# A change to a kernel

A Trainium2 kernel in raw Bass. Each change is traced through the code before it is run; then its result is given, and at the end why.

## The inputs

From the reference program:

~~~python
D_MODEL = 1024
BATCH = 1
SEQ = 256
DEPTH = 2
CHUNK = 64
N_MIXERS = 2
N_A_LAYERS = (DEPTH + 1) // 2
N_B_LAYERS = DEPTH // 2
EPS = 1e-6
RET_HEADS = 4
RET_QK_DIM = D_MODEL // RET_HEADS
RET_V_DIM = 2 * RET_QK_DIM
RET_V_WIDTH = RET_HEADS * RET_V_DIM
RET_IN_WIDTH = 2 * D_MODEL + 2 * RET_V_WIDTH
ROPE_BASE = 10000.0
SGU_BLOCK = 128
SGU_GROUPS = 8
SGU_FFN = 6 * D_MODEL
SGU_HALF = SGU_FFN // 2
SGU_GROUP_DIM = SGU_HALF // SGU_GROUPS
PEER_HEADS = 8
PEER_NKEYS = 128
PEER_EXPERTS = PEER_NKEYS * PEER_NKEYS
PEER_KEY_DIM = 256
PEER_HALF = PEER_KEY_DIM // 2
PEER_TOPK = 16
PEER_TOKEN_BLOCK = 128
DEPTH_2 = 1
MEM_LEN = 256
ATT_WIDTH = D_MODEL // 2
HEAD_DIM = 64
N_ATT_HEADS = ATT_WIDTH // HEAD_DIM
CONV_WIDTH = D_MODEL - ATT_WIDTH
CONV_K = 3
DILATED_PATTERNS = ((128, 1), (512, 4), (2048, 16))
N_MEM_HEADS = 4
MEM_HEAD_DIM = D_MODEL // N_MEM_HEADS
D_FF = 4 * D_MODEL
NORM_EPS = 1e-6
NEG_INF = -1e30
IN_COLS = 3 * ATT_WIDTH + 3 * CONV_WIDTH
def setup_inputs(seed=0):
    out = dict(first_inputs(seed))
    for name, value in second_inputs(seed + 1).items():
        if name != "x":
            out[name + "_2"] = value
    return out
def setup_inputs(seed=0):
    import zlib
    import numpy as np
    out = dict(_drawn_inputs(seed))
    spreads = {}
    factors = {'sgu_b_in': 4.619,
     'sgu_ln_g': 4.043,
     'sgu_ln_b': 7.774,
     'g_mix_2': 3.757,
     'g_attn_out_2': 8.0,
     'g_conv_out_2': 8.0,
     'g_xattn_2': 8.0,
     'g_mem_2': 8.0,
     'g_mlp_2': 4.993,
     'g_final_2': 2.736}
    for name, (base, spread) in spreads.items():
        noise = np.random.default_rng([zlib.crc32(name.encode()), seed]).standard_normal(out[name].shape)
        drawn = base * np.exp(spread * noise) if base else spread * noise
        out[name] = __import__('jax').numpy.asarray(drawn.astype(out[name].dtype))
    for name, factor in factors.items():
        out[name] = (out[name] * factor).astype(out[name].dtype)
    return out
~~~

## The kernel

This version passes the check below. Parts that the changes do not touch are left out, as marked.

~~~python
# ... lines 1 to 3 stand in the diff
from concourse import mybir
F32 = mybir.dt.float32
F32R = mybir.dt.float32r
BF16 = mybir.dt.bfloat16
I32 = mybir.dt.int32
U32 = mybir.dt.uint32
ALU = mybir.AluOpType
ACT = mybir.ActivationFunctionType
AX_X = mybir.AxisListType.X
P = 128
D = 1024
S = 256
TT = S // P
KD = D // P
# ... lines 18 to 25 left out
PEER_HEADS = 8
TOPK = 16
NKEYS = 128
EXPERTS = NKEYS * NKEYS
PICKS = PEER_HEADS * TOPK
# ... lines 31 to 37 left out
RH = 4
BN = 512
BK = 4
ROW_SLOTS = 10
DOTS = 16
DIAGS = 4
# ... lines 44 to 49 stand in the diff
PI_SAFE = 3.1415925
NORM = {0: 0, 1: 1, 2: 2, 3: 3, 6: 4, 4: 5, 5: 6, 7: 7, 8: 8, 9: 9}
def matrices(w):
    out = [(("ada", l), w["ada_w"][l], 8, range(12)) for l in range(2)]
    out += [(("ret_in",), w["ret_w_in"][0], 8, range(12)), (("ret_out",), w["ret_w_out"][0], 16, range(2)),
            (("query", 0), w["peer_w_query"][0], 8, range(4)),
            (("sgu_v",), w["sgu_w_in"][0], 8, range(6, 12)), (("sgu_u",), w["sgu_w_in"][0], 8, range(6)),
            (("sgu_out",), w["sgu_w_out"][0], 24, range(2)),
            (("query", 1), w["peer_w_query"][1], 8, range(4)),
# ... lines 59 to 61 left out
            (("down",), w["w_down_2"], 32, range(2))]
    return out
def k_order(mat, kt):
# ... lines 65 to 79 stand in the diff
def sums_in_order():
    out = [("ada", l, c) for l in range(2) for c in range(12)]
    out += [("ret_in", c) for c in range(12)] + [("ret_y", h) for h in range(RET_HEADS)] + [("ret_out", c) for c in range(2)]
    out += [("query", 0, c) for c in range(4)] + [("peer", 0, t) for t in range(TT)]
    out += [("sgu_v", c) for c in range(6)] + [("sgu_u", c) for c in range(6)] + [("sgu_out", c) for c in range(2)]
    out += [("query", 1, c) for c in range(4)] + [("peer", 1, t) for t in range(TT)]
# ... lines 86 to 91 left out
def small_in_order():
    def turned(n):
        return [("hT", n, t, g) for t in range(TT) for g in range(2)]
# ... lines 95 to 104 stand in the diff
    out += turned(5) + [("attT", 0)]
    for h in range(HEADS):
        out += [("atto", h)] + ([("attT", h + 1)] if h + 1 < HEADS else []) + ([("conv_sq",)] if h == CONV_AT else [])
# ... lines 108 to 112 left out
def two_blocks(nc, w, out):
    MATS = matrices(w)
    blocks, first_block_of = [], {}
    for name, ap, kt, ns in MATS:
        for n in ns:
            first_block_of[name + (n,)] = len(blocks)
            for kb in k_order(name, kt):
                blocks.append(ap[kb * BK * P:(kb + 1) * BK * P, n * BN:(n + 1) * BN].rearrange("(k p) n -> p k n", p=P))
# ... lines 121 to 123 left out
    for (name, _, kt, ns) in MATS:
        for n in ns:
            label = name + (n - 6 if name == ("sgu_v",) else n,)
            last = first_block_of[name + (n,)] + kt // BK - 1
            ends_sum[last] = ("kv", n + 1) if name == ("mem_kv",) else ("sum", SUM[label] + 1)
# ... lines 129 to 135 stand in the diff
        def sb(name, shape, dt=F32):
            return ctx.enter_context(nc.sbuf_tensor(name, shape, dt))
        def sem(name):
# ... lines 139 to 142 left out
        ring = sb("ring", [P, R, BK, BN])
# ... lines 144 to 146 left out
        ring_low = nc.alloc_sbuf_tensor_at("ring_low", [P, R, BK, BN], F32R, offset=ring_base)
        high_base = (nc.sbuf_base + 31) // 32 * 32
        ring_high = sb("ring_high", [P, RH, BK, BN], F32R)
# ... lines 150 to 166 left out
        hT_high, hT_low = at("hT_high", 0, KD, S, dt=F32R), at("hT_low", 2048, KD, S, dt=F32R)
        hT = (hT_high, hT_low)
        m_row, m_gain = at("m_row", 0, 2, 6, D), at("m_gain", 16384, 4, D)
        c_high, c_low, c_full = at("c_high", 12288, KD, P, dt=F32R), at("c_low", 13312, KD, P, dt=F32R), at("c_full", 14336, KD, P)
        r_qT, r_kT = at("r_qT", 4096, KD, S), at("r_kT", 6144, KD, S)
# ... lines 172 to 175 left out
        r_turn, r_int = at("r_turn", 23552, S), at("r_int", 23808, S, dt=I32)
        r_pos, r_ang = at("r_pos", 24064, S, dt=I32), at("r_ang", 24320, S)
        p_s, p_qT, p_keysT = at("p_s", 4096, TT, 2048), at("p_qT", 18432, 2, 4, S), at("p_keysT", 20480, 16, P)
# ... lines 179 to 185 stand in the diff
        p_posf = at("p_posf", 22848, 2, TOPK)
        p_cand, p_best, p_at = at("p_cand", 22880, TOPK, TOPK), at("p_best", 23136, TOPK), at("p_at", 23152, TOPK, dt=U32)
        p_ij, p_ijf, p_eq = at("p_ij", 23168, 2, TOPK, dt=U32), at("p_ijf", 23200, 2, TOPK), at("p_eq", 23232, 2, 256)
        p_i, p_ef, p_d, p_e = (at("p_i", 23744, 2, TOPK), at("p_ef", 23776, TOPK), at("p_d", 23792, TOPK),
                               at("p_e", 23808, TOPK))
        p_idx, p_gate = at("p_idx", 23824, PICKS, dt=I32), at("p_gate", 23952, PICKS)
        p_z, p_dot, p_act, p_w = at("p_z", 24080, 8), at("p_dot", 24088, DOTS), at("p_act", 24104, DOTS), at("p_w", 24120, DOTS)
        p_iota, p_diag = at("p_iota", 24136, TOPK), at("p_diag", 24160, DIAGS, P)
# ... lines 194 to 198 left out
        m_h = nc.alloc_sbuf_tensor_at("m_h", [P, TT, D], F32, offset=mod_base)[:]
        m_kT = nc.alloc_sbuf_tensor_at("m_kT", [P, KD, S], F32, offset=mod_base + 8192)[:]
        m_v = nc.alloc_sbuf_tensor_at("m_v", [P, TT, D], F32, offset=mod_base)[:]
        m_row_gain = nc.alloc_sbuf_tensor_at("m_row_gain", [P, D], F32, offset=mod_base + 8192)[:]
# ... lines 203 to 206 left out
        b_mT = (at("b_m_high", 12296, KD, S, dt=F32R), at("b_m_low", 14344, KD, S, dt=F32R))
# ... lines 208 to 210 left out
        n_qT, n_p, n_pT = at("n_qT", 6144, KD, S), at("n_p", 8192, 2, TT, S), at("n_pT", 9216, 2, TT, S)
        n_oT = (at("n_o_high", 10240, KD, S, dt=F32R), at("n_o_low", 12288, KD, S, dt=F32R))
# ... lines 213 to 240 left out
        uv_in = [sem(f"uv_in{i}") for i in range(ROW_SLOTS)]
# ... lines 242 to 254 left out
        def own(eng, step):
            count, pending = [0], {}
            def did(ins, signal=step, value=None):
                if signal is step:
# ... lines 259 to 262 left out
            def settle():
                for signal, value in pending.values():
                    eng.wait_ge(signal, value)
                pending.clear()
            return did, settle
        def wait_block_free(eng, old):
            if old in ends_sum:
                which, value = ends_sum[old]
                eng.wait_ge(kv_ready if which == "kv" else sum_ready, value)
            else:
                eng.wait_ge(w_used, old + 1 - sum(e <= old for e in ends_sum))
        def block_after(mat, n):
            return min(mat_ends[mat + (n,)][0] + 2, limit - 1)
# ... lines 276 to 287 left out
        loads = [0] * ROW_SLOTS
        for l in range(2):
            for s in range(TT * PICKS):
                loads[SLOT[l][s]] += 1
                landed[l, s] = (uv_in[SLOT[l][s]], 16 * loads[SLOT[l][s]])
# ... lines 293 to 295 left out
        def _(sp):
            with nc.allow_non_contiguous_dma(reason="one vector of 1024"):
                sp.dma_start(col[:, 0:KD], w["c"][0].rearrange("(k p) -> p k", p=P)).then_inc(c_in, 16)
            for i in range(limit):
# ... lines 300 to 312 left out
        def _(pool):
            def load_gain(n, row):
                if n >= 2:
                    pool.wait_ge(gain_used, n - 1)
                pool.dma_start(gain[:, n % 2, :], bc(row, [P, D])).then_inc(gain_in[n % 2], 16)
            def gathers(l):
# ... lines 319 to 332 stand in the diff
                G = nc.gpsimd
                did, settle = own(pool, pool_step)
                pool.wait_ge(conv_in_ready, 1)
# ... lines 336 to 349 left out
            experts = w["peer_uv"].rearrange("l e a d -> (l e) (a d)")
# ... lines 351 to 367 left out
            pool.wait_ge(dot_ready, 2 * TT * PICKS)
            rows = (w["norm_final"], w["g_mix_2"], w["g_xattn_2"], w["g_mlp_2"], w["g_final_2"])
            for n, row in enumerate(rows):
                if n == 4:
                    convolution()
                load_gain(n, row.rearrange("(a d) -> a d", a=1))
        @block.tensor
        def _(pe):
            def open_sum(name):
                i = SUM[name]
                if i >= 3:
                    pe.wait_ge(sum_taken[i % 3], i // 3)
# ... lines 380 to 383 left out
            def split(i):
                pe.wait_ge(w_low, i + 1)
                return ring_high[:, high_at[i]], ring_low[:, i % R]
            def tile_of(lhs, k, t):
                return lhs[:, t, k, :] if len(lhs.shape) == 4 else lhs[:, k, t * P:(t + 1) * P]
            def rows_product(name, mat, n, lhs, kt, before=None):
                open_sum(name)
                acc = sum_of(name)
                order = k_order(mat, kt)
                for step, kb in enumerate(order):
                    if before:
                        before(kb)
                    high, low = split(first_block_of[mat + (n,)] + step)
                    for t in range(TT):
                        for k in range(BK):
                            kk = kb * BK + k
                            a_high, a_low = tile_of(lhs[0], kk, t), tile_of(lhs[1], kk, t)
                            for j, (a, b) in enumerate(((a_high, high), (a_high, low), (a_low, high))):
                                mm = nc.tensor.matmul(acc[:, t, :], a, b[:, k, :],
# ... lines 403 to 412 stand in the diff
                    high, low = split(i)
                    for nt in range(4):
                        for k in range(BK):
                            kk = kb * BK + k
                            n_tile = slice(nt * P, (nt + 1) * P)
                            for j, (a, b) in enumerate(((high, rhs[0]), (high, rhs[1]), (low, rhs[0]))):
                                mm = nc.tensor.matmul(acc[:, nt // 2, nt % 2 * S:(nt % 2 + 1) * S], a[:, k, n_tile], b[:, kk, :],
                                                      start=(kk == 0 and nt % 2 == 0 and j == 0), stop=(kk == kt - 1 and j == 2),
                                                      skip_group_check=True)
                    mm.then_inc(sum_ready if kb == kt // BK - 1 else w_used, 1)
            def turn_rows(n, h):
                for t in range(TT):
                    pe.wait_ge(h_ready, TT * NORM[n] + t + 1)
                    for g in range(2):
                        name = ("hT", n, t, g)
                        open_small(name)
                        for k in range(4):
                            mm = nc.tensor.transpose(small_of(name)[:, k * P:(k + 1) * P],
                                                     h[:, t, (4 * g + k) * P:(4 * g + k + 1) * P], ident[:])
                        mm.then_inc(small_ready, 1)
            def parts_of_hT(n):
                def wait(kb):
                    for t in range(TT):
                        pe.wait_ge(*taken_small(("hT", n, t, kb)))
                return wait
            def wait_hT(n):
                for t in range(TT):
                    for g in range(2):
                        pe.wait_ge(*taken_small(("hT", n, t, g)))
            def retention():
                for c in range(4):
                    columns_product(("ret_in", c), ("ret_in",), c, hT, before=parts_of_hT(0))
                for c in range(4, 12):
                    rows_product(("ret_in", c), ("ret_in",), c, hT, KD)
# ... lines 447 to 459 left out
                for h in range(RET_HEADS):
# ... lines 461 to 463 left out
                    open_sum(name)
# ... lines 465 to 479 left out
                def next_head(kb):
                    if kb + 1 < RET_HEADS:
                        turn_head(kb + 1)
                    for b in (2 * kb, 2 * kb + 1):
# ... lines 484 to 487 left out
            def peer(l):
                n = 1 + 2 * l
                turn_rows(n, p_h)
                def scores(c):
                    pe.wait_ge(keys_in, 16 * (l + 1))
                    pe.wait_ge(*taken_sum(("query", l, c)))
                    for t in range(TT):
                        name = ("scores", l, c, t)
                        open_small(name)
                        for q in range(4):
                            mm = nc.tensor.matmul(small_of(name)[:, q * P:(q + 1) * P], p_qT[:, c % 2, q, t * P:(t + 1) * P],
                                                  p_keysT[:, 4 * c + q, :], start=True, stop=True)
                        mm.then_inc(small_ready, 1)
# ... lines 501 to 517 stand in the diff
                    acc = sum_of(name)
# ... lines 519 to 526 stand in the diff
                        mm.then_inc(uv_used, 1)
                    if h == PEER_HEADS - 1:
                        pe.wait_ge(uv_used, (l * TT + t + 1) * PICKS)
                        pe.sem_inc(sum_ready, 1)
            def memory_block(c, kb):
                if c == 0 and kb == 0:
                    wait_hT(6)
                    last = max(i for i in SUM.values() if i < SUM[("peer", 1, 0)] and i % 3 == kv_pair)
                    pe.wait_ge(sum_taken[kv_pair], last // 3 + 1)
                if c and kb == 0:
                    pe.wait_ge(kv_taken, c)
                acc = pair[kv_pair]
                high, low = split(first_block_of[("mem_kv", c)] + kb)
                for k in range(BK):
                    kk = kb * BK + k
                    if c < 2:
                        for nt in range(4):
                            n_tile = slice(nt * P, (nt + 1) * P)
                            for j, (a, b) in enumerate(((high, hT[0]), (high, hT[1]), (low, hT[0]))):
                                mm = nc.tensor.matmul(acc[:, nt // 2, nt % 2 * S:(nt % 2 + 1) * S], a[:, k, n_tile], b[:, kk, :],
                                                      start=(kk == 0 and nt % 2 == 0 and j == 0), stop=(kk == KD - 1 and j == 2),
                                                      skip_group_check=True)
                    else:
                        for t in range(TT):
                            a_high, a_low = tile_of(hT[0], kk, t), tile_of(hT[1], kk, t)
                            for j, (a, b) in enumerate(((a_high, high), (a_high, low), (a_low, high))):
                                mm = nc.tensor.matmul(acc[:, t, :], a, b[:, k, :], start=(kk == 0 and j == 0),
                                                      stop=(kk == KD - 1 and j == 2))
                mm.then_inc(kv_ready if kb == 1 else w_used, 1)
            def sgu():
                turn_rows(2, s_h)
                for c in range(6):
                    rows_product(("sgu_v", c), ("sgu_v",), 6 + c, hT, KD, parts_of_hT(2))
# ... lines 560 to 574 left out
                for c in range(6):
                    columns_product(("sgu_u", c), ("sgu_u",), c, hT)
# ... lines 577 to 587 left out
                def mix_next(kb):
                    for b in (2 * kb + 2, 2 * kb + 3):
                        if b < CU // 2:
                            mix(b)
                    pe.wait_ge(us_done, 2 * kb + 2)
# ... lines 593 to 596 left out
            def softmax_turned(tag, h, blocks_of):
                name = (tag + "T", h)
                open_small(name)
                for q, src in enumerate(blocks_of):
                    mm = nc.tensor.transpose(small_of(name)[:, q * P:(q + 1) * P], src, ident[:])
                mm.then_inc(small_ready, 1)
            def hybrid():
                pe.wait_ge(kv_taken, 4)
                turn_rows(5, b_h)
                def att_scores(h):
                    name = ("att", h)
                    open_sum(name)
# ... lines 609 to 627 left out
                columns_product(("w_in", 0), ("w_in",), 0, hT, before=parts_of_hT(5))
                columns_product(("w_in", 1), ("w_in",), 1, hT)
                rows_product(("w_in", 2), ("w_in",), 2, hT, KD)
# ... lines 631 to 633 left out
                columns_product(("w_in", 4), ("w_in",), 4, hT)
                att_scores(1)
                att_turn(0)
                columns_product(("w_in", 5), ("w_in",), 5, hT)
                pe.wait_ge(*taken_sum(("w_in", 2)))
                for h in range(HEADS):
# ... lines 640 to 644 left out
                    if h == 0:
                        columns_product(("w_in", 3), ("w_in",), 3, hT)
# ... lines 647 to 652 left out
                def halves(kb):
                    if kb == 1:
# ... lines 655 to 665 left out
                rows_product(("w_out", 0), ("w_out",), 0, b_mT, KD, halves)
                rows_product(("w_out", 1), ("w_out",), 1, b_mT, KD)
            def memory():
                turn_rows(7, b_h)
                def scores(h):
                    name = ("matt", h)
                    open_sum(name)
                    acc = sum_of(name)
                    for t in range(TT):
                        for e in range(2):
                            mm = nc.tensor.matmul(acc[:, t, 0:S], n_qT[:, 2 * h + e, t * P:(t + 1) * P],
                                                  m_kT[:, 2 * h + e, :], start=(e == 0), stop=(e == 1))
                    mm.then_inc(sum_ready, 1)
# ... lines 679 to 691 left out
                def later_heads(kb):
                    if kb == 0:
# ... lines 694 to 700 left out
                columns_product(("q_mem", 0), ("q_mem",), 0, hT, before=parts_of_hT(7))
# ... lines 702 to 716 left out
            def mlp():
# ... lines 718 to 720 left out
                for c in range(2):
                    rows_product(("down", c), ("down",), c, f_a, 32, lambda kb: pe.wait_ge(a_low, kb + 1))
            pe.wait_ge(c_ready, 2)
            for l in range(2):
                for c in range(12):
# ... lines 726 to 730 left out
                    for kb in range(2):
# ... lines 732 to 738 left out
                        mm.then_inc(sum_ready if kb == 1 else w_used, 1)
# ... lines 740 to 748 left out
        def _(dve):
# ... lines 750 to 753 left out
            def lows(upto):
                while split_blocks[0] <= upto:
                    i = split_blocks[0]
                    dve.wait_ge(w_high, i + 1)
                    did(V.tensor_tensor(ring_low[:, i % R], ring[:, i % R], ring_high[:, high_at[i]].bitcast(F32), ALU.subtract),
                        w_low, i + 1)
                    split_blocks[0] += 1
# ... lines 761 to 765 left out
            def lows_hT(n):
                for t in range(TT):
                    for g in range(2):
                        name = ("hT", n, t, g)
                        part = (slice(None), slice(4 * g, 4 * g + 4), slice(t * P, (t + 1) * P))
                        low_of(hT_low[part], hT_high[part], small_of(name)[:, :].rearrange("p (k t) -> p k t", t=P), name)
            def norm(n, src, dst, scale, shift=None, gain_row=None, tmp=None):
                i = NORM[n]
                tmp = dst if tmp is None else tmp
                settle()
                if n == 6:
                    dve.wait_ge(mem_in, 16)
                    dve.wait_ge(mem_gain_in, 16)
                dve.sem_inc(x_ready, 1)
                if gain_row is not None:
                    dve.wait_ge(gain_in[gain_row % 2], 16 * (gain_row // 2 + 1))
                if n != 6:
                    for t in range(TT):
                        did(V.tensor_tensor(tmp[:, t, :], src[:, t, :], scale, ALU.mult))
                    settle()
                if gain_row is not None:
                    dve.sem_inc(gain_used, 1)
                dve.wait_ge(root_ready, i + 1)
                did(V.reciprocal(rstd[:], root[:]))
                settle()
                for t in range(TT):
                    if n == 6:
                        ins = V.scalar_tensor_tensor(out=dst[:, t, :], in0=src[:, t, :], scalar=rstd[:, t:t + 1], in1=scale,
                                                     op0=ALU.mult, op1=ALU.mult)
                    elif shift is None:
                        ins = V.tensor_scalar(dst[:, t, :], tmp[:, t, :], rstd[:, t:t + 1], None, ALU.mult)
                    else:
                        ins = V.scalar_tensor_tensor(out=dst[:, t, :], in0=tmp[:, t, :], scalar=rstd[:, t:t + 1], in1=shift,
                                                     op0=ALU.mult, op1=ALU.add)
                    did(ins, h_ready, TT * i + t + 1)
            def add_product(name, c, tmp, gate=None):
# ... lines 802 to 804 left out
                if gate is None:
# ... lines 806 to 814 left out
            def modulations():
# ... lines 816 to 818 left out
                for l in range(2):
                    flat = m_row[0:1, l].rearrange("p a d -> p (a d)")
                    for c in range(12):
                        name = ("ada", l, c)
                        lows(block_after(("ada", l), c))
# ... lines 824 to 826 left out
                        if l == 1 and c == 7:
                            dve.wait_ge(x_in, 16)
                            dve.wait_ge(mod_in[0], 16)
                            norm(0, x, r_h, mod[:, 0, 1, :], mod[:, 0, 0, :])
                            lows(block_after(("ada", l), 8))
                            lows_hT(0)
                    settle()
                    dve.wait_ge(m_gain_in, 64)
                    for j, part in enumerate((1, 4)):
                        did(V.scalar_tensor_tensor(out=m_row[0:1, l, part, :], in0=m_row[0:1, l, part, :], scalar=1.0,
# ... lines 837 to 839 left out
            def rotary_tables():
# ... lines 841 to 849 left out
                for part in (TWO_PI_1, TWO_PI_2, TWO_PI_3):
                    did(V.scalar_tensor_tensor(out=r_ang, in0=r_turn, scalar=-part, in1=r_ang, op0=ALU.mult, op1=ALU.add))
# ... lines 852 to 877 left out
            def retention():
                for c in range(12):
                    lows(block_after(("ret_in",), c))
# ... lines 881 to 916 left out
                for c in range(2):
                    lows(block_after(("ret_out",), c))
                    add_product(("ret_out", c), c, r_tmp[:, :, :], mod[:, 0, 2, :])
                sublayer_done()
            def choose(l, i, step):
                t, h = divmod(i, PEER_HEADS)
                unit = l * UNITS + i
                sq = [P, TOPK, TOPK]
                cand = p_cand.rearrange("p a b -> p (a b)")
                rows = [p_s[:, t, h * 256 + p * P:h * 256 + (p + 1) * P] for p in range(2)]
                eqs = [p_eq[:, p, :].rearrange("p (a b) -> p a b", b=TOPK) for p in range(2)]
                chose_before()
                if step == 0:
                    dve.wait_ge(*taken_small(("scores", l, h // 2, t)))
# ... lines 931 to 972 left out
                elif step == 15:
                    chose(V.tensor_reduce(p_i.rearrange("p a b -> p (a b)"), p_eq.rearrange("p a (b c) -> p (a b) c", c=TOPK), AX_X, ALU.add))
                    chose(V.tensor_scalar(p_gate[:, h * TOPK:(h + 1) * TOPK], p_e, p_z[:, 1:2], None, ALU.mult))
                    chose_before()
                    chose(V.tensor_scalar(p_ef, p_i[:, 0, :], float(NKEYS), float(l * EXPERTS), ALU.mult, ALU.add))
                    chose_before()
                    chose(V.tensor_tensor(p_idx[:, h * TOPK:(h + 1) * TOPK], p_ef, p_i[:, 1, :], ALU.add), idx_ready, unit + 1)
# ... lines 980 to 986 stand in the diff
                n = 1 + 2 * l
# ... lines 988 to 1005 stand in the diff
                        late = LEAD + 2
                        if i == 0 and k < STEPS // 2:
                            choose(l, 1, 2 * k)
                            choose(l, 1, 2 * k + 1)
                        if 0 < i < UNITS - 1 and k < late:
# ... lines 1011 to 1020 stand in the diff
                sublayer_done()
            def add_experts(l, t):
# ... lines 1023 to 1033 left out
            def sgu():
                did(V.memset(s_wsT[CHUNK:P, :, 0:CHUNK], 0.0), ws_zero, 1)
                dve.wait_ge(mod_in[0], 32)
                norm(2, x, s_h, mod[:, 0, 1, :], mod[:, 0, 0, :])
                lows_hT(2)
                dve.wait_ge(sgu_in, 16 * 6)
                for c in range(6):
                    name = ("sgu_v", c)
                    lows(block_after(("sgu_v",), 6 + c))
# ... lines 1043 to 1048 left out
                lows(block_after(("sgu_u",), 0))
# ... lines 1050 to 1053 left out
                lows(block_after(("sgu_u",), 1))
# ... lines 1055 to 1059 left out
                lows(block_after(("sgu_u",), 2))
# ... lines 1061 to 1064 left out
                lows(block_after(("sgu_u",), 3))
                did(V.tensor_scalar(ms[:], hs[:, 4:6], 1.0 / HALF, EPS, ALU.mult, ALU.add), v_ms, 1)
                lows(block_after(("sgu_u",), 4))
# ... lines 1068 to 1072 left out
                lows(block_after(("sgu_u",), 5))
                for b in range(CU // 2):
# ... lines 1075 to 1096 left out
                    if b >= 2 and b % 2 == 0:
                        lows(first_block_of[("sgu_out", 0)] + b // 2 + 1)
                us_low(CU // 2 - 1)
                for c in range(2):
                    lows(block_after(("sgu_out",), c))
                    add_product(("sgu_out", c), c, s_vbias[:, 0:1024].rearrange("p (a b) -> p a b", b=512), mod[:, 0, 2, :])
                sublayer_done()
            def hybrid():
                norm(4, x, x, gain[:, 0, :], gain_row=0, tmp=b_h)
                norm(5, x, b_h, gain[:, 1, :], gain_row=1)
                lows_hT(5)
                def att_max(h):
                    name = ("att", h)
                    dve.wait_ge(sum_ready, SUM[name] + 1)
                    for t, (a, b) in enumerate(((0, P), (P, 384))):
# ... lines 1112 to 1114 left out
                    for t, (a, b) in enumerate(((0, P), (P, 384))):
# ... lines 1116 to 1118 left out
                def att_sum(h):
                    dve.wait_ge(e_ready, 2 * (h + 1))
                    for t, (a, b) in enumerate(((0, P), (P, 384))):
# ... lines 1122 to 1139 left out
                for c in range(3):
                    lows(block_after(("w_in",), c))
# ... lines 1142 to 1145 left out
                lows(block_after(("w_in",), 4))
                att_max(1)
                lows(block_after(("w_in",), 5))
# ... lines 1149 to 1156 left out
                lows(block_after(("w_in",), 3))
# ... lines 1158 to 1194 left out
                for c in range(2):
                    lows(block_after(("w_out",), c))
                    add_product(("w_out", c), c, None)
            def memory():
                norm(7, x, b_h, gain[:, 0, :], gain_row=2)
                lows_hT(7)
                lows(block_after(("q_mem",), 0))
# ... lines 1202 to 1217 left out
                for h in range(0, MEM_HEADS, 2):
# ... lines 1219 to 1223 left out
                    if h == 0:
                        lows(block_after(("q_mem",), 1))
# ... lines 1226 to 1232 left out
                for c in range(2):
                    lows(block_after(("o_mem",), c))
                    add_product(("o_mem", c), c, None)
            def mlp():
                norm(8, x, b_h, gain[:, 1, :], gain_row=3)
                lows_hT(8)
                for c in range(8):
                    lows(block_after(("up",), c))
# ... lines 1241 to 1245 left out
                for c in range(2):
                    lows(block_after(("down",), c))
                    add_product(("down", c), c, None)
                norm(9, x, b_h, gain[:, 0, :], gain_row=4)
# ... lines 1250 to 1262 left out
        def _(act):
# ... lines 1264 to 1266 left out
            def highs(upto):
                while split_blocks[0] <= upto:
                    i = split_blocks[0]
                    if high_before[i] is not None:
                        wait_block_free(act, high_before[i])
                    act.wait_ge(w_in[i % R], 16 * (i // R + 1))
                    did(A.activation(ring_high[:, high_at[i]], ring[:, i % R], ACT.Copy), w_high, i + 1)
                    split_blocks[0] += 1
# ... lines 1275 to 1285 left out
            def take_hT(n):
                for t in range(TT):
                    for g in range(2):
                        name = ("hT", n, t, g)
                        act.wait_ge(small_ready, SMALL[name] + 1)
                        high_of(hT_high[:, 4 * g:4 * g + 4, t * P:(t + 1) * P],
                                small_of(name)[:, :].rearrange("p (k t) -> p k t", t=P))
# ... lines 1293 to 1300 left out
            def retention():
                load_keys(0)
                for c in range(4):
                    highs(block_after(("ret_in",), c))
# ... lines 1305 to 1309 left out
                for c in range(4):
                    highs(block_after(("ret_in",), 4 + c))
                    take_sum(("ret_in", 4 + c), r_v[:, :, c * 512:(c + 1) * 512])
                for c in range(4):
                    highs(block_after(("ret_in",), 8 + c))
# ... lines 1315 to 1334 left out
                for c in range(2):
                    highs(block_after(("ret_out",), c))
            def load_keys(l):
                act.dma_start(p_keysT, w["keys_turned"][l]).then_inc(keys_in, 16)
            def peer(l):
                n = 1 + 2 * l
                act.wait_ge(x_ready, NORM[n] + 1)
                if l == 0:
                    act.dma_start(p_iota, bc(w["iota"], [P, TOPK])).then_inc(iota_in, 16)
                if l == 1:
                    act.dma_start(m_row_gain, bc(w["g_mem_2"].rearrange("(a d) -> a d", a=1), [P, D])).then_inc(mem_gain_in, 16)
                    act.dma_start(m_h, w["mem_2"][0].rearrange("(t p) d -> p t d", p=P)).then_inc(mem_in, 16)
                norm_root(n, x)
                take_hT(n)
                def exponentials(i):
                    act.wait_ge(best_ready, l * UNITS + i + 1)
                    did(A.activation(p_e, p_d, ACT.Exp), exp_ready, l * UNITS + i + 1)
                def take_query(c):
                    take_sum(("query", l, c), columns(p_qT[:, c % 2]))
                def take_scores(c):
# ... lines 1355 to 1384 stand in the diff
                        act.wait_ge(dot_ready, n + 1)
                        d = n % DOTS
                        did(A.activation(p_act[:, d:d + 1], p_dot[:, d:d + 1], ACT.Gelu_apprx_tanh))
                        settle()
                        did(A.activation(p_w[:, d:d + 1], p_act[:, d:d + 1], ACT.Copy, scale=p_gate[:, s % PICKS:s % PICKS + 1]))
                        settle()
                        if n >= DIAGS:
                            act.wait_ge(uv_used, n - DIAGS + 1)
# ... lines 1393 to 1400 stand in the diff
                act.dma_start(s_ws, w["sgu_w_s"][0].rearrange("g i j -> i g j")).then_inc(sgu_in, 16)
                act.dma_start(s_vbias, bc(w["sgu_b_in"][0:1, HALF:2 * HALF], [P, HALF])).then_inc(sgu_in, 16)
                act.dma_start(s_bs.rearrange("p g i -> p (g i)"), bc(w["sgu_b_s"].rearrange("a g i -> a (g i)"), [P, GROUPS * P])).then_inc(sgu_in, 16)
# ... lines 1404 to 1408 left out
                take_hT(2)
                for c in range(6):
                    highs(block_after(("sgu_v",), 6 + c))
# ... lines 1412 to 1423 left out
                for c in range(6):
                    name = ("sgu_u", c)
                    highs(block_after(("sgu_u",), c))
# ... lines 1427 to 1435 left out
                for b in range(CU // 2):
                    act.wait_ge(us_ready, b + 1)
                    high_of(s_us[0][:, 2 * b:2 * b + 2, :], s_t[:, 4 + 2 * (b % 2):6 + 2 * (b % 2), :])
                    if b >= 2 and b % 2 == 0:
                        highs(first_block_of[("sgu_out", 0)] + b // 2 + 1)
                load_keys(1)
                for c in range(2):
                    highs(block_after(("sgu_out",), c))
            def hybrid():
# ... lines 1445 to 1453 left out
                take_hT(5)
                def exponentials(h):
                    act.wait_ge(smax_ready, h + 1)
                    for t, (a, b) in enumerate(((0, P), (P, 384))):
                        sm = b_sm[:, h % 2, a:b]
                        did(A.activation(sm, sm, ACT.Exp, bias=hp[h % 2][:, 2 + t:3 + t], scale=HD ** -0.5), e_ready, 2 * h + t + 1)
# ... lines 1460 to 1462 left out
                for step, (c, dst) in enumerate(chunks):
                    highs(block_after(("w_in",), c))
                    if dst is not None:
# ... lines 1466 to 1468 left out
                    if step >= 2:
                        exponentials(step - 2)
                for h in range(2, HEADS - 1):
                    take_turned(h + 1)
                    if h + 2 < HEADS:
                        exponentials(h + 2)
# ... lines 1475 to 1484 left out
                for c in range(2):
                    highs(block_after(("w_out",), c))
            def memory():
                norm_root(7, x)
                take_hT(7)
                def queries(c):
                    take_sum(("q_mem", c), columns(n_qT[:, 4 * c:4 * c + 4, :]))
                def exponentials(h):
                    act.wait_ge(smax_ready, HEADS + h + 1)
                    if h >= 2:
                        act.wait_ge(*taken_small(("mattT", h - 2)))
                    for t in range(TT):
                        did(A.activation(n_p[:, h % 2, t, :], sum_of(("matt", h))[:, t, 0:S], ACT.Exp, bias=hp[h % 2][:, 2 + t:3 + t],
                                         scale=256 ** -0.5, accum_out=hp[h % 2][:, 4 + t:5 + t]), e_ready, 2 * (HEADS + h) + t + 1)
                def turned_and_out(h):
                    for g in (h, h + 1):
                        take_small(("mattT", g), n_pT[:, g % 2, :, :].rearrange("p m t -> p (m t)"), small_of(("mattT", g))[:, :])
                    for g in (h, h + 1):
                        act.wait_ge(small_ready, SMALL[("matto", g)] + 1)
                        high_of(n_oT[0][:, 2 * g:2 * g + 2, :].rearrange("p e t -> p (e t)"), small_of(("matto", g))[:, :])
                        if h == 0:
                            exponentials(g + 2)
                highs(block_after(("q_mem",), 0))
                queries(0)
                exponentials(0)
                exponentials(1)
                highs(block_after(("q_mem",), 1))
# ... lines 1512 to 1514 left out
                for c in range(2):
                    highs(block_after(("o_mem",), c))
            def mlp():
                norm_root(8, x)
                take_hT(8)
                for c in range(8):
                    name = ("up", c)
                    highs(block_after(("up",), c))
# ... lines 1523 to 1530 left out
                for c in range(2):
                    highs(block_after(("down",), c))
# ... lines 1533 to 1537 left out
            for k in range(KD):
# ... lines 1539 to 1541 left out
            for l in range(2):
                for c in range(12):
                    highs(block_after(("ada", l), c))
                    if l == 1 and c == 7:
                        norm_root(0, x)
                        highs(block_after(("ada", l), 8))
                        take_hT(0)
# ... lines 1549 to 1555 left out
def shape_constants():
# ... lines 1557 to 1572 left out
    return {"ident": np.eye(P, dtype=f), "decay": decay, "att_mask": fold(mask), "att_many": fold(many),
            "inv_freq": inv_freq.reshape(P, 1), "iota": np.arange(TOPK, dtype=f).reshape(1, TOPK)}
# ... lines 1575 to 1594 left out
~~~

## The check

Each version is built for the chip and then run in the instruction-level simulator with its race detector on. The run must end, and the outputs must be finite and agree with the reference within bounds. A version can fail by a data race, a semaphore race, a deadlock, NaN or inf, wrong values, a read of memory that it has not written, or a refusal by the build. The simulator fills memory that was never written with NaN and refuses most reads of bytes that still belong to an earlier tile.

## Change 1, to the kernel above

~~~diff
--- before.py
+++ after.py
@@ -1,3 +1,4 @@
+import collections
 from contextlib import ExitStack
 import numpy as np
 import concourse.bass as bass
@@ -44,6 +45,9 @@
 STEPS = 16
 LEAD = 7
 CONV_AT = 4
+OPEN_AT = 40
+OPEN_LOW_AT = 200
+KV_UNIT = 3
 TWO_PI_1 = 6.28125
 TWO_PI_2 = 0.0019350051879882812
 TWO_PI_3 = float(2 * np.pi - 6.28125 - 0.0019350051879882812)
@@ -65,15 +69,19 @@
     order = list(range(kt // BK))
     return order[::-1] if mat == ("w_out",) else order
 def pick_slots():
-    at = [[s % ROW_SLOTS for s in range(TT * PICKS)],
-          [s % 8 for s in range(TT * PICKS // 2 + 32)] + [s % ROW_SLOTS for s in range(TT * PICKS // 2 - 32)]]
-    before, held = [], {}
+    opened = [{0: (0, 1, 2, 3, 4, 6, 7), OPEN_AT: (5, 8, 9)}, {0: (0, 1, 2, 3, 4, 6, 7), OPEN_AT: (5,), OPEN_LOW_AT: (8, 9)}]
+    at, before, held = [], [], {}
     for l in range(2):
-        row = []
-        for s, slot in enumerate(at[l]):
-            row.append(held.get(slot))
+        free, row, old = collections.deque(), [], []
+        for s in range(TT * PICKS):
+            free.extendleft(reversed(opened[l].get(s, ())))
+            slot = free.popleft()
+            free.append(slot)
+            row.append(slot)
+            old.append(held.get(slot))
             held[slot] = l * TT * PICKS + s
-        before.append(row)
+        at.append(row)
+        before.append(old)
     return at, before
 def numbered(names):
     return {name: i for i, name in enumerate(names)}
@@ -95,10 +103,9 @@
     out = turned(0) + [("ret_s", h) for h in range(RET_HEADS)] + [("ygT", b) for b in range(8)]
     for l in range(2):
         out += turned(1 + 2 * l)
-        out += [("scores", l, c, t) for c in range(3) for t in range(TT)]
+        out += [("scores", l, c, t) for c in range(4) for t in range(TT)]
         if l == 1:
             out += turned(6)
-        out += [("scores", l, 3, t) for t in range(TT)]
         if l == 0:
             out += turned(2) + [("wsT", b) for b in range(2)] + [("ws_sum", b) for b in range(2)]
             out += [("mixed", b) for b in range(CU // 2)]
@@ -129,7 +136,9 @@
             mat_ends[name + (n,)] = [first_block_of[name + (n,)] + kt // BK - 1]
     limit = len(blocks)
     kv_first = first_block_of[("mem_kv", 0)]
-    high_at = [i % 2 if kv_first <= i < kv_first + 8 else i % RH for i in range(limit)]
+    query_first = [first_block_of[("query", l, 0)] for l in range(2)]
+    paired = {i for l in range(2) for i in range(query_first[l], query_first[l] + 10)} | set(range(kv_first, kv_first + 10))
+    high_at = [i % 2 if i in paired else i % RH for i in range(limit)]
     high_before = [max((j for j in range(i) if high_at[j] == high_at[i]), default=None) for i in range(limit)]
     SLOT, SLOT_BEFORE = pick_slots()
     with ExitStack() as ctx:
@@ -179,7 +188,7 @@
         arena_rows = [at(f"uv{i}", 8192 + 2048 * i, 2, D) for i in range(6)]
         low_rows = [at(f"uv_low{i}", 2048 * i, 2, D) for i in range(2)]
         high_rows = [nc.alloc_sbuf_tensor_at(f"uv_high{i}", [P, 2, D], F32, offset=high_base + 8192 * (2 + i))[:] for i in range(2)]
-        uv_rows = [arena_rows + low_rows + high_rows, arena_rows + high_rows + low_rows]
+        uv_rows = arena_rows + high_rows + low_rows
         p_h = nc.alloc_sbuf_tensor_at("p_h", [P, TT, D], F32, offset=gain_base)[:]
         p_tmp = at("p_tmp", 4096, D)
         p_row, p_top, p_pos = at("p_row", 22528, 2, NKEYS), at("p_top", 22784, 2, TOPK), at("p_pos", 22816, 2, TOPK, dt=U32)
@@ -319,14 +328,14 @@
                 for s in range(TT * PICKS):
                     if s % TOPK == 0:
                         pool.wait_ge(idx_ready, l * UNITS + s // TOPK + 1)
-                    if s == 5:
+                    if s == OPEN_AT:
                         pool.wait_ge(small_ready, SMALL[("scores", l, 3, TT - 1)] + 1)
-                    if l == 1 and SLOT[l][s] >= 8:
+                    if l == 1 and s == OPEN_LOW_AT:
                         pool.wait_ge(kv_ready, 4)
                     if SLOT_BEFORE[l][s] is not None:
                         pool.wait_ge(uv_used, SLOT_BEFORE[l][s] + 1)
                     k = s % PICKS
-                    nc.gpsimd.indirect_dma_start(uv_rows[l][SLOT[l][s]].rearrange("p a d -> p (a d)"), None, experts,
+                    nc.gpsimd.indirect_dma_start(uv_rows[SLOT[l][s]].rearrange("p a d -> p (a d)"), None, experts,
                                                  bass.IndirectOffsetOnAxis(ap=p_idx[:, k:k + 1], axis=0))\
                         .then_inc(landed[l, s][0], 16)
             def convolution():
@@ -403,10 +412,12 @@
                                                       start=(step == 0 and k == 0 and j == 0),
                                                       stop=(step == len(order) - 1 and k == BK - 1 and j == 2))
                     mm.then_inc(sum_ready if step == len(order) - 1 else w_used, 1)
-            def columns_product(name, mat, n, rhs, kt=KD, before=None):
-                open_sum(name)
+            def columns_product(name, mat, n, rhs, kt=KD, before=None, parts=None):
+                parts = range(kt // BK) if parts is None else parts
+                if 0 in parts:
+                    open_sum(name)
                 acc = sum_of(name)
-                for kb in range(kt // BK):
+                for kb in parts:
                     if before:
                         before(kb)
                     i = first_block_of[mat + (n,)] + kb
@@ -501,17 +512,21 @@
                 columns_product(("query", l, 0), ("query", l), 0, hT, before=parts_of_hT(n))
                 scores(0)
                 columns_product(("query", l, 1), ("query", l), 1, hT)
-                columns_product(("query", l, 2), ("query", l), 2, hT)
                 scores(1)
-                columns_product(("query", l, 3), ("query", l), 3, hT)
-                scores(2)
-                if l == 1:
-                    turn_rows(6, m_h)
-                scores(3)
+                def between(s):
+                    if s in (2, 10, 18, 26):
+                        part = (2, 10, 18, 26).index(s)
+                        c = 2 + part // 2
+                        columns_product(("query", l, c), ("query", l), c, hT, parts=(part % 2,))
+                    if s in (16, 32):
+                        scores(1 + s // 16)
+                    if l == 1 and s == 36:
+                        turn_rows(6, m_h)
+                    j = s // TOPK - KV_UNIT
+                    if l == 1 and s % TOPK == 0 and 0 <= j < 8:
+                        memory_block(j // 2, j % 2)
                 for i in range(UNITS):
                     t, h = divmod(i, PEER_HEADS)
-                    if l == 1 and i < 8:
-                        memory_block(i // 2, i % 2)
                     name = ("peer", l, t)
                     if h == 0:
                         open_sum(name)
@@ -519,8 +534,9 @@
                     for k in range(h * TOPK, (h + 1) * TOPK):
                         s = t * PICKS + k
                         n = l * TT * PICKS + s
+                        between(s)
                         pe.wait_ge(diag_ready, n + 1)
-                        v = uv_rows[l][SLOT[l][s]][:, 1, :]
+                        v = uv_rows[SLOT[l][s]][:, 1, :]
                         for half in range(2):
                             mm = nc.tensor.matmul(acc[:, half, :], p_diag[:, n % DIAGS, :], v[:, half * 512:(half + 1) * 512],
                                                   start=(k == 0), stop=(k == PICKS - 1))
@@ -980,7 +996,7 @@
             def dot(l, s):
                 dve.wait_ge(*landed[l, s])
                 n = l * TT * PICKS + s
-                u = uv_rows[l][SLOT[l][s]][:, 0, :]
+                u = uv_rows[SLOT[l][s]][:, 0, :]
                 V.tensor_tensor_reduce(out=u, in0=u, in1=p_h[:, s // PICKS, :], scale=1.0, scalar=0.0, op0=ALU.mult, op1=ALU.add,
                                        accum_out=p_dot[:, n % DOTS:n % DOTS + 1]).then_inc(dot_ready, 1)
             def peer(l):
@@ -988,18 +1004,16 @@
                 dve.wait_ge(mod_in[1], 16 * (l + 1))
                 norm(n, x, p_h, mod[:, 1, 1, :], mod[:, 1, 0, :])
                 lows_hT(n)
-                lows(block_after(("query", l), 0))
+                first = query_first[l]
+                lows(first + 2)
+                if l == 1:
+                    norm(6, m_h, m_h, m_row_gain)
+                lows(first + 3)
                 dve.wait_ge(iota_in, 16)
                 for step in range(STEPS):
                     choose(l, 0, step)
-                for c in range(1, 3):
-                    lows(block_after(("query", l), c))
-                settle()
-                if l == 1:
-                    norm(6, m_h, m_h, m_row_gain)
-                    lows_hT(6)
-                    lows(kv_first + 1)
-                    settle()
+                lows(first + 4)
+                settle()
                 for i in range(UNITS):
                     for k in range(TOPK):
                         dot(l, i * TOPK + k)
@@ -1011,10 +1025,15 @@
                             choose(l, i + 1, k + LEAD)
                         if i + 2 < UNITS and k >= late:
                             choose(l, i + 2, k - late)
-                        if k == late and l == 1 and i < 8:
-                            lows(min(kv_first + i + 2, limit - 1))
-                        if k == late and l == 0 and i == 1:
-                            lows(block_after(("query", l), 3))
+                        s = i * TOPK + k
+                        if s in (3, 9, 17):
+                            lows(first + 5 + (3, 9, 17).index(s))
+                        if s == 40:
+                            if l == 1:
+                                lows_hT(6)
+                            lows(first + 9)
+                        if k == late and l == 1 and KV_UNIT <= i < KV_UNIT + 8:
+                            lows(kv_first + i - KV_UNIT + 2)
                     if i == PEER_HEADS:
                         add_experts(l, 0)
                 add_experts(l, 1)
@@ -1355,30 +1374,26 @@
                     for t in range(TT):
                         name = ("scores", l, c, t)
                         take_small(name, p_s[:, t, c * 512:(c + 1) * 512], small_of(name)[:, :])
-                highs(block_after(("query", l), 0))
-                take_query(0)
-                take_scores(0)
-                highs(block_after(("query", l), 1))
-                take_query(1)
-                exponentials(0)
-                highs(block_after(("query", l), 2))
-                take_query(2)
-                take_scores(1)
-                take_query(3)
-                take_scores(2)
+                first = query_first[l]
                 if l == 1:
                     norm_root(6, m_h)
-                    take_hT(6)
-                    highs(kv_first + 1)
-                take_scores(3)
+                highs(first + 2)
+                take_query(0)
+                highs(first + 3)
+                take_scores(0)
+                highs(first + 4)
+                exponentials(0)
+                take_query(1)
+                take_scores(1)
+                highs(first + 5)
                 for i in range(UNITS):
-                    if l == 1 and i in (2, 4, 6, 8):
-                        c = i // 2 - 1
+                    if l == 1 and i in (5, 7, 9, 11):
+                        c = (i - KV_UNIT) // 2 - 1
                         act.wait_ge(kv_ready, c + 1)
                         dst = columns(m_kT[:, 4 * c:4 * c + 4, :]) if c < 2 else m_v[:, :, (c - 2) * 512:(c - 1) * 512]
                         did(A.activation(dst, pair[kv_pair][:, :, :], ACT.Copy), kv_taken, c + 1)
-                    if l == 1 and i < 8:
-                        highs(min(kv_first + i + 2, limit - 1))
+                    if l == 1 and KV_UNIT <= i < KV_UNIT + 8:
+                        highs(kv_first + i - KV_UNIT + 2)
                     for k in range(TOPK):
                         s = i * TOPK + k
                         n = l * TT * PICKS + s
@@ -1393,8 +1408,16 @@
                         did(A.activation(p_diag[:, n % DIAGS, :], ident[:], ACT.Copy, scale=p_w[:, d:d + 1]), diag_ready, n + 1)
                         if k == (6 if i == 0 else 4) and i + 1 < UNITS:
                             exponentials(i + 1)
-                        if l == 0 and i == 1 and k == 8:
-                            highs(block_after(("query", l), 3))
+                        if s in (6, 14):
+                            highs(first + 6 + s // 14)
+                        if s in (13, 29):
+                            take_query(2 + s // 29)
+                        if s in (18, 34):
+                            take_scores(2 + s // 34)
+                        if s == 38:
+                            if l == 1:
+                                take_hT(6)
+                            highs(first + 9)
                 act.wait_ge(uv_used, TT * PICKS * (l + 1))
             def sgu():
                 act.wait_ge(x_ready, NORM[2] + 1)
~~~

### Trace

1. Hunks in order.
 - Import of `collections`.
 - New constants `OPEN_AT=40`, `OPEN_LOW_AT=200`, `KV_UNIT=3`.
 - `pick_slots` becomes a queue of opened row slots.
 - `small_in_order` puts all eight score pieces before `turned(6)`.
 - `high_at` puts ten blocks from each query start, and ten from `kv_first`, into ring_high slots 0 and 1.
 - `uv_rows` becomes one list: 0 to 5 arena, 6 and 7 ring_high slots 2 and 3, 8 and 9 over hT.
 - Pool moves its opening waits.
 - `columns_product` takes `parts`.
 - PE moves query 2 and 3, scores 2 and 3, turn 6 and the memory blocks into `between(s)`.
 - DVE and ACT move `lows`, `highs`, takes and norm 6.

2. Block numbers. ada takes 48 blocks, ret_in 24 (48..71), ret_out 8 (72..79), query 0 takes 80..87, sgu_v 88..99, sgu_u 100..111, sgu_out 112..123, and query 1 takes 124..131. The matrix list between query 1 and down is partly left out; 132..139 for mem_kv is the layout the old `kv_first` code suggests. Blocks 80..89 alternate between high slots 0 and 1, so block 80 follows 76, 81 follows 77, 82 follows 80. `highs` waits for each through `wait_block_free`.

3. Can gathers enter ring_high slots 2 and 3 too early? In layer 0 the first such row is s=5 (slot 6). Its predecessors there are blocks 78 and 79 of ret_out. The gather sits behind `idx_ready` of unit 0, which needs scores 0, which needs query 0, and PE completes matmuls in order after ret_out. After the layer, block 90 takes slot 2, whose previous holder in `high_before` is 78. That wait is weak, but ACT first executes `act.wait_ge(uv_used, TT * PICKS * (l + 1))`. That line closes it.

4. Row queue by hand. s=0..6 give 0,1,2,3,4,6,7; s=7 gives 0 again with before=0, and the wait is `uv_used` of 1. At s=40 the front becomes 5,8,9. Row 5 is words 18432..20480, exactly p_qT; rows 8 and 9 are words 0..4096, exactly hT. Pool waits there for the last score piece, after the last read of p_qT and of hT in layer 0. In layer 1 rows 8 and 9 open at s=200 behind `kv_ready` 4. Both hold.

5. Sums. query 0 of layer 0 is sum 42, so the four queries are 42..45 and peer is 46, 47. Peer 46 shares buffer 1 with query 1 (43), which ACT takes before its loop. Query 2 (44) uses buffer 2 and query 3 (45) buffer 0, neither the buffer of peer 46. Peer 47 shares buffer 2 with query 2, long taken. `sum_ready` is met in the order 44 (s=10), 45 (s=26), 46 (s=127). Opening peer before query 2 therefore does no harm.

6. Loop of layer 0.
 - PE at s=2 needs low 84, made by `lows(first + 4)` before the loop.
 - At s=10 it needs 85: DVE makes it at s=3, from ACT's `highs(first + 5)` before the loop.
 - ACT at s=6 makes 86 once 84 is used (PE s=2); DVE lows it at s=9 for PE s=18.
 - ACT at s=14 makes 87 once query 2 ends (PE s=10); DVE at s=17, PE at s=26.
 - ACT takes query 2 at s=13, PE scores at s=16, ACT takes them at s=18. Query 3: 29, 32, 34.
 - At s=38 `highs(first + 9)` needs 87 used, true since s=26.
 No ring of waits appears. `choose` of unit 4 starts at s=41, with scores 2 taken at s=18. p_qT halves are rewritten only after their scores were taken.

7. Prologue of layer 0. ACT: highs 82, take query 0, highs 83, take scores 0, highs 84, exponentials 0. Highs 84 needs 82 used, that is query 1 kb 0, which needs low 82; DVE makes it before its choice. This closes.

8. Prologue of layer 1 has one more pair. ACT runs
   `if l == 1: norm_root(6, m_h)` and then `highs(first + 2)`.
 DVE runs `lows(first + 2)` and then `if l == 1: norm(6, m_h, m_h, m_row_gain)`.
 The order differs between the engines. Does either wait on the other?

9. DVE side. `lows(126)` executes `dve.wait_ge(w_high, i + 1)` with i=126, so it needs `w_high` at 127. What has ACT produced before this point? Its last call in sgu is `highs(block_after(("sgu_out",), 1))`, with end 118+6-1=123 and 123+2=125. So `w_high` stands at 126. Block 126 is made only by the new `highs(first + 2)`, behind `norm_root(6, m_h)` in ACT's own stream.

10. ACT side. The body of `norm_root` is left out. What it must wait for can be read from its callers: `memory()` and `mlp()` on ACT open with `norm_root(7, x)` and `norm_root(8, x)` with no wait in front, although DVE has just written x, and DVE announces each norm only by `dve.sem_inc(x_ready, 1)`. For n=6 DVE first waits for `mem_in` and `mem_gain_in` and then increments `x_ready`, which is how the arrival of m_h would reach ACT. So norm_root(6) very probably waits for `x_ready` >= NORM[6]+1 = 5. The increments are norms 0, 1, 2, 3 and then 6: the fifth is inside DVE's `norm(6, ...)`.

11. Join the two. ACT at norm_root(6) needs the fifth `x_ready`, behind DVE's `lows(126)`. DVE at `lows(126)` needs `w_high` 127, behind ACT's norm_root(6). Both queues are strict FIFO, so neither later instruction can pass. No other engine increments `x_ready` or `w_high` in the printed lines. In the removed code, ACT called `highs(block_after(("query", l), 0))` up to `c` = 2 before norm_root(6), so DVE's lows before norm 6 were all covered; the move to the front took that away. PE stops after query 0 and scores 0 at most, and Pool waits on `idx_ready`.

12. Remaining places. Memory blocks: unit 3 (s=48) needs `sum_taken[kv_pair]`. With peer sums 66 and 67 in buffers 0 and 1, the pair is presumably 2, whose last user is 65, query 3, taken at s=29. `highs(kv_first + i - KV_UNIT + 2)` ends at 141, so slots 2 and 3 are untouched while rows 6 and 7 live. Turn 6 at s=36 is taken at s=38, with ACT's diag 38 needing uses only up to s=34. These are sound.

13. Weighing. Layer 0 traces clean. In layer 1, ACT and DVE wait on each other before the experts start, on every schedule, provided the unseen `norm_root` waits for `x_ready`, as its bare calls demand. The forecast is a deadlock.

Verdict before the run: it deadlocks (chance of passing: 7 in 100).

### Result

The version deadlocked.

~~~text
DeadlockException: Deadlock detected!
simulate(): machine quiescent with 8 timeline(s) still parked — deadlock:
  Core 0: ACT waits for DVE, DVE waits for ACT.
  Core 0: ACT is stuck at I-18032 (Activation, kernel.py:1302): x_ready (Sem126) is 4 and must be >= 5. DVE I-13276 (EventSemaphore, just before kernel.py:805) would add 1, but comes 3 instructions after I-13269, where DVE is stuck; 5 more instructions would add to it.
  Core 0: DVE is stuck at I-13269 (TensorTensor, kernel.py:774): w_high (Sem104) is 126 and must be >= 127. ACT I-18041 (Activation, kernel.py:1292) would add 1, but comes 5 instructions after I-18032, where ACT is stuck; 69 more instructions would add to it.
  Core 0: PE is stuck at I-7178 (EventSemaphore, just before kernel.py:509): sum_taken2 (Sem111) is 20 and must be >= 21. ACT I-18043 (Activation, kernel.py:1317) would add 1, but comes 6 instructions after I-18032, where ACT is stuck; 13 more instructions would add to it.
  Core 0: PL is stuck at I-1600 (EventSemaphore, just before kernel.py:338): idx_ready (Sem150) is 16 and must be >= 17. DVE I-13336 (TensorTensor, kernel.py:995) would add 1, but comes 40 instructions after I-13269, where DVE is stuck; 15 more instructions would add to it.
  Core 0: SP is stuck at I-416 (DMACopy, kernel.py:311): w_used (Sem107) is 69 and must be >= 70. PE I-7237 (Matmult, kernel.py:430) would add 1, but comes 57 instructions after I-7178, where PE is stuck; 40 more instructions would add to it.
~~~

## Trying a fix

Step 11 found this fault: ACT at `norm_root(6, m_h)` has `x_ready` 4 of 5, and DVE at `lows(first + 2)` has `w_high` 126 of 127. ACT must make block 126 before the norm, matching DVE's order; PE, Pool and SP only wait downstream.

~~~diff
--- before.py
+++ after.py
@@ -1376,7 +1376,7 @@
                         take_small(name, p_s[:, t, c * 512:(c + 1) * 512], small_of(name)[:, :])
                 first = query_first[l]
+                highs(first + 2)
                 if l == 1:
                     norm_root(6, m_h)
-                highs(first + 2)
                 take_query(0)
                 highs(first + 3)
~~~

`highs(first + 2)` now needs only block 126 loaded and block 124 used. PE uses 124 in query 0, whose lows DVE has already made and whose hT parts ACT and DVE have already made, so DVE's `lows` passes, norm 6 raises `x_ready` to 5 and ACT follows. Layer 0 is unchanged. The remaining risk lies in layer 1 beyond the stall, never yet run: turn 6, the memory blocks and the rows opened at s=200. Recounting their waits shows no cycle, so passing is likely. Chance of passing: 85 in 100.

The patched version passed the check.

The run confirms that the patched version passes, layer 1 included; it was not run on a chip. The patch cures the fault and gives up only `norm_root(6, m_h)` standing before `highs(first + 2)` on ACT. "ACT must make block 126 before the norm" is too strong: DVE could instead run norm 6 before `lows(first + 2)`, since blocks 124 and 125 already have their low parts; no run tested that. The try's recount of turn 6 and the memory blocks rests in part on left-out lines, such as the body of `open_small` and the value of `kv_pair`; the pass, not the recount, is the evidence.

## Why change 1 failed

The rule comes from the code and the message: when in-order queues stop in a circle, each at a wait whose remaining increments all lie behind the next queue's wait, none of these waits can be met. Before the change, ACT's three query `highs` stood before norm 6 and made every block that DVE's `lows` before norm 6 waited for. The Trainium skill's page "TensorE: Matmul & The Clock Gate" calls the ACT and DVE queues strict FIFO, so a chip would hang too (not run).

The trace in hindsight. Steps 9 to 11 decided it, and they hold: each increment lay behind the other engine's wait, and the message confirms the four counts.

Step 10 rested on a left-out body, `norm_root`, and inferred its wait from the callers; the message's ACT Activation waiting for `x_ready` >= 5 settles it. Step 2's mem_kv numbers 132 to 139 and step 12's "presumably 2" for `kv_pair` rest on left-out lines, and the message leaves them open. Steps 3 to 7 and 12 named no second fault, and the pass of the patched version agrees, for the simulator only.

To carry over. When a change moves a wait or an increment on one of several engines that signal each other, write the new orders of these engines side by side with the semaphore counts. One increment behind another engine's wait is harmless in itself; check that such waits do not close a circle in which each needs an increment behind the next.
